# A change to a kernel

A Trainium2 kernel in Tile. Each change is traced through the code before it is run; then its result is given, and at the end why.

## The inputs

From the reference program:

~~~python
D_MODEL = 1024
BATCH = 1
SEQ = 2048
DEPTH = 1
D_MIX = D_MODEL
A_HEADS = 4
A_HEAD_DIM = 128
A_WIDTH = A_HEADS * A_HEAD_DIM
SGU_CHUNK = 128
B_HEADS = 4
B_HEAD_V = 128
B_HEAD_K = 64
B_WIDTH_V = B_HEADS * B_HEAD_V
B_WIDTH_K = B_HEADS * B_HEAD_K
GATE_RANK = 16
GATE_TAU = 16.0
GLA_CHUNK = 64
OFF_U = 0
OFF_V = OFF_U + A_WIDTH
OFF_Q = OFF_V + A_WIDTH
OFF_K = OFF_Q + B_WIDTH_K
OFF_BV = OFF_K + B_WIDTH_K
OFF_G = OFF_BV + B_WIDTH_V
OFF_LR = OFF_G + B_WIDTH_V
D_IN = OFF_LR + GATE_RANK
D_FF = 2816
CONV_K = 3
EPS = 1e-6
kernel_name = "hybrid_sgu_gla_convffn_block"
_first_inputs = setup_inputs
_narrow_inputs = setup_inputs
~~~

The reference program's inputs, by name, type and shape:

~~~text
x: float32 [1, 2048, 1024]
norm_mix_pre: float32 [1, 1024]
w_in: float32 [1, 1024, 2576]
sgu_ln_g: float32 [1, 512]
sgu_ln_b: float32 [1, 512]
sgu_w_s: float32 [1, 4, 128, 128]
sgu_b: float32 [1, 4, 128]
gla_w_gk: float32 [1, 16, 256]
gla_b_gk: float32 [1, 256]
gla_norm_g: float32 [1, 128]
w_out: float32 [1, 1024, 1024]
norm_mix_post: float32 [1, 1024]
norm_ffn_pre: float32 [1, 1024]
w_up: float32 [1, 1024, 5632]
conv_w: float32 [1, 3, 5632]
conv_b: float32 [1, 5632]
w_down: float32 [1, 2816, 1024]
norm_ffn_post: float32 [1, 1024]
~~~

## The kernel

This version passes the check below.

~~~python
from contextlib import ExitStack
import concourse.bass as bass
from concourse import mybir
from concourse.masks import make_identity
from concourse._compat import with_exitstack
F32 = mybir.dt.float32
F32R = mybir.dt.float32r
BF16 = mybir.dt.bfloat16
U32 = mybir.dt.uint32
AF = mybir.ActivationFunctionType
ALU = mybir.AluOpType
AX = mybir.AxisListType
PSUM = bass.MemoryType.PSUM
DRAM = bass.MemoryType.DRAM
P = 128
D = 1024
S = 2048
KT = D // P
T = 512
NB = S // T
TT = T // P
NH = 4
EPS = 1e-6
DFF = 2816
NPAIR = DFF // P
LEVELS = (64, 32, 16, 8, 4, 2, 1)
GROUPS = ((0, 6), (6, 12), (12, 18), (18, 22))
TAU = 16.0
@with_exitstack
def layer_kernel(ctx, tc, x, w_ch, w_gl, w_tk, w_o, w_up, w_dn, w_gk, wsT, cols, conv, rows, sgub,
                 lvl, tri, sel, out):
    nc = tc.nc
    V, A, G, PE = nc.vector, nc.scalar, nc.gpsimd, nc.tensor
    const = ctx.enter_context(tc.tile_pool(name="const", bufs=1))
    com = ctx.enter_context(tc.tile_pool(name="com", bufs=2))
    pp = ctx.enter_context(tc.tile_pool(name="pp", bufs=4, space=PSUM))
    dram = ctx.enter_context(tc.tile_pool(name="dram", bufs=1, space=DRAM))
    def bank(name, acc=False):
        return pp.tile([P, 512], F32, tag="acc" if acc else "ps", name=name)
    mix_d = [dram.tile([T, D], F32, tag=f"mix{b}", name=f"mix{b}") for b in range(NB)]
    ident = const.tile([P, P], F32, name="ident")
    make_identity(nc, ident)
    col_sb = const.tile([P, 32], F32, name="col_sb")
    nc.scalar.dma_start(out=col_sb, in_=cols)
    c_pre, c_ffn = col_sb[:, 0:8], col_sb[:, 8:16]
    c_lng, c_gk, c_gn = col_sb[:, 16:20], col_sb[:, 20:22], col_sb[:, 22:23]
    mhalf = const.tile([P, 8], F32, name="mhalf")
    V.memset(mhalf, -0.5)
    def split_lo(eng, lo, full, hi):
        eng.tensor_tensor(out=lo, in0=full, in1=hi.bitcast(F32), op=ALU.subtract)
    wcount = [0]
    def weight(src, n, name, eng=None):
        raw = com.tile([P, 1056], F32, tag="wraw", name=f"r{name}", bufs=2)
        nc.sync.dma_start(out=raw[:, :n], in_=src)
        hi = com.tile([P, 1056], F32R, tag="whi", name=f"h{name}", bufs=3)
        lo = com.tile([P, 1056], F32R, tag="wlo", name=f"l{name}", bufs=3)
        A.copy(out=hi[:, :n], in_=raw[:, :n])
        wcount[0] += 1
        split_lo(G if wcount[0] % 2 else V, lo[:, :n], raw[:, :n], hi[:, :n])
        return hi, lo
    def rstd_of(ms, n, inv, name):
        r = com.tile([P, 8], F32, tag="rstd", name=name, bufs=8)
        V.tensor_scalar(out=r[:, :n], in0=ms, scalar1=inv, scalar2=EPS, op0=ALU.mult, op1=ALU.add)
        G.tensor_tensor(out=r[:, :n], in0=r[:, :n], in1=mhalf[:, :n], op=ALU.pow)
        return r
    def sumsq(src, name):
        junk = com.tile([P, D], BF16, tag="junk", name=f"j{name}", bufs=1)
        ss = com.tile([P, 1], F32, tag="ss", name=f"s{name}", bufs=8)
        A.activation(out=junk, in_=src, func=AF.Square, accum_out=ss)
        return ss
    def to_channels(xt, gcol, name):
        hi, lo = [], []
        for kt in range(KT):
            ps = bank(f"{name}t{kt}")
            for t in range(TT):
                PE.transpose(out=ps[:, t * P:(t + 1) * P], in_=xt[t][:, kt * P:(kt + 1) * P],
                             identity=ident)
            a = com.tile([P, T], F32R, tag="hhi", name=f"{name}hi{kt}", bufs=KT)
            b = com.tile([P, T], F32R, tag="hlo", name=f"{name}lo{kt}", bufs=KT)
            A.activation(out=a, in_=ps, func=AF.Identity, scale=gcol[:, kt:kt + 1])
            V.scalar_tensor_tensor(out=b, in0=ps, scalar=gcol[:, kt:kt + 1], in1=a.bitcast(F32),
                                   op0=ALU.mult, op1=ALU.subtract)
            hi.append(a)
            lo.append(b)
        return hi, lo
    def chan_mm(ps, hi, lo, hh, hl, m=P):
        for kt in range(KT):
            sl = slice(kt * m, (kt + 1) * m)
            PE.matmul(ps, lhsT=hi[:, sl], rhs=hh[kt], start=(kt == 0), stop=False)
            PE.matmul(ps, lhsT=hi[:, sl], rhs=hl[kt], start=False, stop=False)
            PE.matmul(ps, lhsT=lo[:, sl], rhs=hh[kt], start=False, stop=(kt == KT - 1))
    def token_steps(srcs, kper, n, hh, hl, name, done):
        nk = kper * len(srcs)
        ps = [bank(f"{name}a{t}", acc=True) for t in range(TT)]
        for i, src in enumerate(srcs):
            hi, lo = weight(src, kper * n, f"{name}w{i}")
            for t in range(TT):
                for j in range(kper):
                    kt = i * kper + j
                    a = hh[kt][:, t * P:(t + 1) * P]
                    b = hl[kt][:, t * P:(t + 1) * P]
                    sl = slice(j * n, (j + 1) * n)
                    PE.matmul(ps[t][:, :n], lhsT=a, rhs=hi[:, sl], start=(kt == 0), stop=False)
                    PE.matmul(ps[t][:, :n], lhsT=a, rhs=lo[:, sl], start=False, stop=False)
                    PE.matmul(ps[t][:, :n], lhsT=b, rhs=hi[:, sl], start=False, stop=(kt == nk - 1))
                if i == len(srcs) - 1:
                    done(t, ps[t])
            yield
    def run(steps):
        for _ in steps:
            pass
    def weave(main, side, ratio):
        side = iter(side)
        due = 0.0
        for _ in main:
            due += ratio
            while due >= 1.0:
                next(side, None)
                due -= 1.0
        run(side)
    def mix_phase(mp, late):
        one = mp.enter_context(tc.tile_pool(name="one", bufs=1))
        w1 = mp.enter_context(tc.tile_pool(name="w1", bufs=2))
        wg_sb = one.tile([16, 256], F32, name="wg_sb")
        nc.scalar.dma_start(out=wg_sb, in_=w_gk)
        sel_sb = one.tile([P, 2], F32, name="sel_sb")
        nc.scalar.dma_start(out=sel_sb, in_=sel)
        lvl_sb = one.tile([P, len(LEVELS) * 64], U32, name="lvl_sb")
        nc.scalar.dma_start(out=lvl_sb, in_=lvl)
        ws_sb = one.tile([P, NH, P], F32, name="ws_sb")
        nc.scalar.dma_start(out=ws_sb, in_=wsT)
        tri_sb = one.tile([P, P], F32, name="tri_sb")
        nc.scalar.dma_start(out=tri_sb, in_=tri)
        ch_sb = one.tile([P, NH, P], F32, name="ch_sb")
        nc.scalar.dma_start(out=ch_sb, in_=sgub.partition_broadcast(P))
        def sgu_consts():
            lnb = w1.tile([P, 512], F32, tag="u", name="lnb")
            nc.scalar.dma_start(out=lnb, in_=rows[2, 0:512].partition_broadcast(P))
            V.tensor_tensor(out=ws_sb, in0=ws_sb, in1=tri_sb.unsqueeze(1).to_broadcast([P, NH, P]),
                            op=ALU.mult)
            ps = bank("chps")
            for h in range(NH):
                PE.matmul(ps[:, h * P:(h + 1) * P], lhsT=lnb[:, h * P:(h + 1) * P], rhs=ws_sb[:, h, :],
                          start=True, stop=True)
            V.tensor_tensor(out=ch_sb, in0=ch_sb, in1=ps.rearrange("p (h t) -> p h t", h=NH), op=ALU.add)
        ones = one.tile([P, P], F32, name="ones")
        V.memset(ones, 1.0)
        state = one.tile([P, 2, 256], F32, name="state")
        V.memset(state, 0.0)
        attn = []
        for i in range(2):
            t = one.tile([P, 2, 2, 2, P], F32, name=f"attn{i}")
            G.memset(t, 0.0)
            attn.append(t)
        klow = []
        for i in range(2):
            t = one.tile([P, 2, 256], F32, name=f"klow{i}")
            G.memset(t, 0.0)
            klow.append(t)
        def mix_in(b, prev):
            n = f"b{b}"
            xt = []
            for t in range(TT):
                xa = com.tile([P, D], F32, tag="xin", name=f"{n}x{t}", bufs=4)
                r0 = b * T + t * P
                nc.sync.dma_start(out=xa, in_=x[r0:r0 + P, :])
                ss = sumsq(xa, f"{n}x{t}")
                r = rstd_of(ss, 1, 1.0 / D, f"{n}r{t}")
                V.tensor_scalar(out=xa, in0=xa, scalar1=r[:, 0:1], scalar2=None, op0=ALU.mult)
                xt.append(xa)
            hh, hl = to_channels(xt, c_pre, n)
            lrT_ps = bank(f"{n}lrT")
            lr = w1.tile([P, TT, 16], F32, tag="lr", name=f"{n}lr", bufs=1)
            vb = [w1.tile([P, 512], F32, tag="vb", name=f"{n}vb{t}", bufs=4) for t in range(TT)]
            def evac_lr(t, ps):
                V.tensor_copy(out=lr[:, t, :], in_=ps[:, 0:16])
                A.copy(out=vb[t][:, 0:248], in_=ps[:, 16:264])
            run(token_steps([w_gl[0, i] for i in range(2)], 4, 264, hh, hl, f"{n}g0", evac_lr))
            for t in range(TT):
                PE.transpose(out=lrT_ps[0:16, t * P:(t + 1) * P], in_=lr[:, t, :], identity=ident)
            lrT = w1.tile([16, T], F32, tag="z", name=f"{n}lrT", bufs=1)
            V.tensor_copy(out=lrT, in_=lrT_ps[0:16, :])
            cum = w1.tile([P, 2, T], F32, tag="cum", name=f"{n}cum", bufs=1)
            for ht in range(2):
                zp = bank(f"{n}z{ht}")
                PE.matmul(zp, lhsT=wg_sb[:, ht * P:(ht + 1) * P], rhs=lrT, start=True, stop=True)
                e = w1.tile([P, T], F32, tag="lv", name=f"{n}ze{ht}", bufs=4)
                m = w1.tile([P, T], F32, tag="lv", name=f"{n}zm{ht}", bufs=4)
                A.activation(out=e, in_=zp, func=AF.Abs, bias=c_gk[:, ht:ht + 1])
                V.tensor_scalar(out=m, in0=zp, scalar1=c_gk[:, ht:ht + 1], scalar2=0.0,
                                op0=ALU.add, op1=ALU.min)
                A.activation(out=e, in_=e, func=AF.Exp, scale=-1.0)
                A.activation(out=e, in_=e, func=AF.Ln, bias=1.0)
                V.tensor_tensor(out=m, in0=m, in1=e, op=ALU.subtract)
                for c in range(TT):
                    cs = slice(c * P, (c + 1) * P)
                    V.tensor_tensor_scan(out=cum[:, ht, cs], data0=ones, data1=m[:, cs], initial=0.0,
                                         op0=ALU.mult, op1=ALU.add)
            qT = w1.tile([P, 2, T], F32, tag="qT", name=f"{n}q", bufs=1)
            kT = w1.tile([P, 2, T], F32, tag="kT", name=f"{n}k", bufs=1)
            for i in range(4):
                hi, lo = weight(w_ch[i], D, f"{n}qk{i}")
                ps = bank(f"{n}qk{i}")
                chan_mm(ps, hi, lo, hh, hl)
                if i < 2:
                    A.activation(out=qT[:, i, :], in_=ps, func=AF.Copy, scale=0.125)
                else:
                    A.copy(out=kT[:, i - 2, :], in_=ps)
            run(token_steps([w_gl[1, i] for i in range(2)], 4, 264, hh, hl, f"{n}g1",
                            lambda t, ps: A.copy(out=vb[t][:, 248:512], in_=ps[:, 0:264])))
            oh = [late.tile([P, T], F32R, tag="ohi", name=f"{n}oh{h}", bufs=4) for h in range(NH)]
            ol = [late.tile([P, T], F32R, tag="olo", name=f"{n}ol{h}", bufs=4) for h in range(NH)]
            ohb = late.tile([P, NH, T], F32R, tag="ohb", name=f"{n}ohb", bufs=1)
            olb = late.tile([P, NH, T], F32R, tag="olb", name=f"{n}olb", bufs=1)
            sg = [w1.tile([P, 512], F32, tag="sg", name=f"{n}sg{t}", bufs=4) for t in range(TT)]
            if b == 0:
                sgu_consts()
            def side():
                if prev is not None:
                    yield from mix_out(b - 1, *prev)
                def gate(t, ps):
                    A.activation(out=sg[t], in_=ps, func=AF.Abs)
                    A.activation(out=sg[t], in_=sg[t], func=AF.Exp, scale=-1.0)
                    A.activation(out=sg[t], in_=sg[t], func=AF.Ln, bias=1.0)
                    V.scalar_tensor_tensor(out=sg[t], in0=ps, scalar=0.0, in1=sg[t], op0=ALU.min,
                                           op1=ALU.subtract)
                    A.activation(out=sg[t], in_=sg[t], func=AF.Exp)
                    V.tensor_tensor(out=sg[t], in0=sg[t], in1=ps, op=ALU.mult)
                yield from token_steps([w_tk[0, i] for i in range(4)], 2, 512, hh, hl, f"{n}g", gate)
                va = [w1.tile([P, 512], F32, tag="va", name=f"{n}va{t}", bufs=4) for t in range(TT)]
                def norm_va(t, ps):
                    v = va[t]
                    A.activation(out=v, in_=ps, func=AF.Gelu)
                    st = w1.tile([P, 6], F32, tag="bns", name=f"{n}st{t}", bufs=4)
                    mv = w1.tile([P, 2], F32, tag="bna", name=f"{n}mv{t}", bufs=4)
                    V.bn_stats(out=st, in_=v)
                    V.bn_aggr(out=mv, in_=st)
                    r = rstd_of(mv[:, 1:2], 1, 1.0, f"{n}lr{t}")
                    V.tensor_scalar(out=v, in0=v, scalar1=mv[:, 0:1], scalar2=r[:, 0:1],
                                    op0=ALU.subtract, op1=ALU.mult)
                yield from token_steps([w_tk[1, i] for i in range(4)], 2, 512, hh, hl, f"{n}va", norm_va)
                for h in range(NH):
                    hi, lo = weight(w_ch[4 + h], D, f"{n}u{h}")
                    ps = bank(f"{n}u{h}")
                    chan_mm(ps, hi, lo, hh, hl)
                    u = w1.tile([P, T], F32, tag="u", name=f"{n}u{h}")
                    A.activation(out=u, in_=ps, func=AF.Gelu)
                    zp = bank(f"{n}sz{h}")
                    for t in range(TT):
                        PE.matmul(zp[:, t * P:(t + 1) * P], lhsT=va[t][:, h * P:(h + 1) * P],
                                  rhs=ws_sb[:, h, :], start=True, stop=True)
                    z = w1.tile([P, T], F32, tag="z", name=f"{n}zs{h}", bufs=1)
                    V.scalar_tensor_tensor(out=z.rearrange("p (c t) -> p c t", c=TT),
                                           in0=zp.rearrange("p (c t) -> p c t", c=TT),
                                           scalar=c_lng[:, h:h + 1],
                                           in1=ch_sb[:, h:h + 1, :].to_broadcast([P, TT, P]),
                                           op0=ALU.mult, op1=ALU.add)
                    V.tensor_tensor(out=z, in0=z, in1=u, op=ALU.mult)
                    A.copy(out=oh[h], in_=z)
                    split_lo(V, ol[h], z, oh[h])
                    yield
            def main():
                for hb in range(2):
                    yield from gla_half(b, hb, cum, qT, kT, vb, sg, ohb, olb, state, attn[hb], klow,
                                        lvl_sb, sel_sb, w1)
            weave(main(), side(), 1.5 if prev is not None else 0.8)
            return oh + [ohb[:, h, :] for h in range(NH)], ol + [olb[:, h, :] for h in range(NH)]
        def mix_out(b, oh, ol):
            n = f"b{b}"
            for half in range(2):
                def evac(t, ps):
                    m = late.tile([P, 512], F32, tag="mo", name=f"{n}mo{t}", bufs=2)
                    if t % 2:
                        V.tensor_copy(out=m, in_=ps)
                    else:
                        A.copy(out=m, in_=ps)
                    nc.scalar.dma_start(out=mix_d[b][t * P:(t + 1) * P, half * 512:(half + 1) * 512],
                                        in_=m)
                yield from token_steps([w_o[half, i] for i in range(4)], 2, 512, oh, ol,
                                       f"{n}mx{half}", evac)
        prev = None
        for b in range(NB):
            prev = mix_in(b, prev)
        return mix_out(NB - 1, *prev)
    def gla_half(b, hb, cum, qT, kT, vb, sg, ohb, olb, state, attn, klow, lvl_sb, sel_sb, w1):
        n = f"b{b}h{hb}"
        tok = slice(hb * 256, (hb + 1) * 256)
        B, q, k = cum[:, :, tok], qT[:, :, tok], kT[:, :, tok]
        eb = w1.tile([P, 2, 256], F32, tag="eb", name=f"{n}eb", bufs=1)
        A.activation(out=eb, in_=B, func=AF.Exp, scale=1.0 / TAU)
        last = w1.tile([P, 2, 2], F32, tag="last", name=f"{n}last")
        V.tensor_copy(out=last, in_=eb.rearrange("p a (c t) -> p a c t", c=2)[:, :, :, P - 1])
        V.tensor_tensor(out=eb, in0=eb, in1=q, op=ALU.mult)
        B4 = B.rearrange("p a (c t) -> p a c t", c=2)
        kd = w1.tile([P, 2, 256], F32, tag="lv", name=f"{n}kd", bufs=4)
        V.tensor_tensor(out=kd.rearrange("p a (c t) -> p a c t", c=2),
                        in0=B4[:, :, :, P - 1:P].to_broadcast([P, 2, 2, P]), in1=B4, op=ALU.subtract)
        A.activation(out=kd, in_=kd, func=AF.Exp, scale=1.0 / TAU)
        V.tensor_tensor(out=kd, in0=kd, in1=k, op=ALU.mult)
        kps = bank(f"{n}kps")
        for c in range(2):
            for ht in range(2):
                o = (c * 2 + ht) * P
                PE.transpose(out=kps[:, o:o + P], in_=kd[:, ht, c * P:(c + 1) * P], identity=ident)
        kdec = w1.tile([P, 512], F32, tag="kdec", name=f"{n}kdec", bufs=1)
        A.copy(out=kdec, in_=kps)
        qk = w1.tile([P, 2, 256], F32, tag="lv", name=f"{n}qk", bufs=4)
        V.tensor_tensor(out=qk, in0=q, in1=k, op=ALU.mult)
        dps = bank(f"{n}dps")
        for c in range(2):
            for ht in range(2):
                o = c * 4 + ht * 2
                PE.matmul(dps[:, o:o + 2], lhsT=qk[:, ht, c * P:(c + 1) * P], rhs=sel_sb,
                          start=True, stop=True)
        dg = w1.tile([P, 8], F32, tag="dg", name=f"{n}dg")
        V.tensor_copy(out=dg, in_=dps[:, 0:8])
        yield
        for li, s in enumerate(LEVELS):
            g = 256 // (2 * s)
            gc = P // (2 * s)
            def view(ap):
                return ap.rearrange("p a (g two s) -> p a g two s", two=2, s=s)
            Bv = view(B)
            e = w1.tile([P, 2, 256], F32, tag="lv", name=f"{n}e{s}", bufs=4)
            ev = view(e)
            ref = Bv[:, :, :, 0, s - 1:s].to_broadcast([P, 2, g, s])
            V.tensor_tensor(out=ev[:, :, :, 1, :], in0=Bv[:, :, :, 1, :], in1=ref, op=ALU.subtract)
            V.tensor_tensor(out=ev[:, :, :, 0, :], in0=ref, in1=Bv[:, :, :, 0, :], op=ALU.subtract)
            A.activation(out=e, in_=e, func=AF.Exp, scale=1.0 / TAU)
            qu = w1.tile([P, 2, P], F32, tag="qu", name=f"{n}qu{s}", bufs=2)
            V.tensor_tensor(out=qu.rearrange("p a (g s) -> p a g s", s=s), in0=view(q)[:, :, :, 1, :],
                            in1=ev[:, :, :, 1, :], op=ALU.mult)
            kl = klow[li % 2]
            V.tensor_tensor(out=view(kl)[:, :, :, 0, :], in0=view(k)[:, :, :, 0, :],
                            in1=ev[:, :, :, 0, :], op=ALU.mult)
            mk = lvl_sb[:, li * 64:(li + 1) * 64].rearrange("p (g s) -> p g s", s=s)
            pss = [bank(f"{n}lv{s}{par}") for par in range(2)]
            for c in range(2):
                for ht in range(2):
                    for par in range(2):
                        r = slice(par * 64, par * 64 + 64)
                        o = (c * 2 + ht) * 64
                        PE.matmul(pss[par][:, o:o + 64], lhsT=kl[r, ht, c * P:(c + 1) * P],
                                  rhs=qu[r, ht, c * 64:(c + 1) * 64], start=True, stop=True)
            for par in range(2):
                av = attn[:, par].rearrange("p c a (g two s) -> p (c a) g two s", two=2, s=s)
                V.copy_predicated(out=av[:, :, :, 1, :], mask=mk.unsqueeze(1).to_broadcast([P, 4, gc, s]),
                                  data=pss[par][:, 0:256].rearrange("p (x g s) -> p x g s", x=4, s=s))
            yield
        os = []
        for c in range(2):
            t = hb * 2 + c
            ops = bank(f"{n}o{c}")
            for ht in range(2):
                PE.matmul(ops[:, ht * 256:(ht + 1) * 256], lhsT=eb[:, ht, c * P:(c + 1) * P],
                          rhs=state[:, ht, :], start=True, stop=False)
                for par in range(2):
                    h = ht * 2 + par
                    hs = slice(h * P, (h + 1) * P)
                    PE.matmul(ops[:, hs], lhsT=attn[:, par, c, ht, :], rhs=vb[t][:, hs],
                              start=False, stop=(par == 1))
            sps = bank(f"{n}s{c}")
            for h in range(NH):
                r = slice((h % 2) * 64, (h % 2) * 64 + 64)
                o = c * 256 + h * 64
                PE.matmul(sps[r, (h // 2) * P:(h // 2 + 1) * P], lhsT=kdec[:, o:o + 64],
                          rhs=vb[t][:, h * P:(h + 1) * P], start=True, stop=True)
            for h in range(NH):
                ht, r = h // 2, slice((h % 2) * 64, (h % 2) * 64 + 64)
                st = state[r, ht, (h % 2) * P:(h % 2 + 1) * P]
                V.scalar_tensor_tensor(out=st, in0=st, scalar=last[r, ht, c:c + 1],
                                       in1=sps[r, ht * P:(ht + 1) * P], op0=ALU.mult, op1=ALU.add)
            o = w1.tile([P, 512], F32, tag="o", name=f"{n}os{c}")
            for h in range(NH):
                hs = slice(h * P, (h + 1) * P)
                V.scalar_tensor_tensor(out=o[:, hs], in0=vb[t][:, hs],
                                       scalar=dg[:, c * 4 + h:c * 4 + h + 1], in1=ops[:, hs],
                                       op0=ALU.mult, op1=ALU.add)
            os.append(o)
            yield
        for c in range(2):
            t = hb * 2 + c
            o = os[c]
            sq = w1.tile([P, P], BF16, tag="sq", name=f"{n}sq{c}", bufs=1)
            ss = w1.tile([P, 4], F32, tag="os", name=f"{n}oss{c}")
            for h in range(NH):
                A.activation(out=sq, in_=o[:, h * P:(h + 1) * P], func=AF.Square,
                             accum_out=ss[:, h:h + 1])
            rr = rstd_of(ss, 4, 1.0 / P, f"{n}orr{c}")
            for h in range(NH):
                hs = slice(h * P, (h + 1) * P)
                V.scalar_tensor_tensor(out=o[:, hs], in0=o[:, hs], scalar=rr[:, h:h + 1],
                                       in1=sg[t][:, hs], op0=ALU.mult, op1=ALU.mult)
            yield
        for c in range(2):
            t = hb * 2 + c
            tp = bank(f"{n}ot{c}")
            for h in range(NH):
                hs = slice(h * P, (h + 1) * P)
                PE.transpose(out=tp[:, hs], in_=os[c][:, hs], identity=ident)
            tsl = slice(t * P, (t + 1) * P)
            tp3 = tp.rearrange("p (h t) -> p h t", h=NH)
            A.activation(out=ohb[:, :, tsl], in_=tp3, func=AF.Identity, scale=c_gn)
            V.scalar_tensor_tensor(out=olb[:, :, tsl], in0=tp3, scalar=c_gn,
                                   in1=ohb[:, :, tsl].bitcast(F32), op0=ALU.mult, op1=ALU.subtract)
        yield
    def ffn_phase(fp, mix_rest, late):
        w2 = fp.enter_context(tc.tile_pool(name="w2", bufs=2))
        gpost = w2.tile([P, D], F32, name="gpost", bufs=1)
        gfin = w2.tile([P, D], F32, name="gfin", bufs=1)
        nc.scalar.dma_start(out=gpost, in_=rows[0].partition_broadcast(P))
        nc.scalar.dma_start(out=gfin, in_=rows[1].partition_broadcast(P))
        cv = w2.tile([P, 44, 4], F32, name="cv", bufs=1)
        nc.scalar.dma_start(out=cv, in_=conv)
        halo = w2.tile([P, 44, 2], F32, name="halo", bufs=1)
        V.memset(halo, 0.0)
        def conv_tile(ps, i, y):
            def w(j):
                return cv[:, i, j:j + 1]
            A.activation(out=y, in_=ps, func=AF.Identity, scale=w(2), bias=w(3))
            V.scalar_tensor_tensor(out=y[:, 1:T], in0=ps[:, 0:T - 1], scalar=w(1), in1=y[:, 1:T],
                                   op0=ALU.mult, op1=ALU.add)
            V.scalar_tensor_tensor(out=y[:, 2:T], in0=ps[:, 0:T - 2], scalar=w(0), in1=y[:, 2:T],
                                   op0=ALU.mult, op1=ALU.add)
            V.scalar_tensor_tensor(out=y[:, 0:1], in0=halo[:, i, 1:2], scalar=w(1), in1=y[:, 0:1],
                                   op0=ALU.mult, op1=ALU.add)
            V.scalar_tensor_tensor(out=y[:, 0:2], in0=halo[:, i, :], scalar=w(0), in1=y[:, 0:2],
                                   op0=ALU.mult, op1=ALU.add)
            V.tensor_copy(out=halo[:, i, :], in_=ps[:, T - 2:T])
        def prologue(b):
            n = f"f{b}"
            x1, xt = [], []
            for t in range(TT):
                xa = w2.tile([P, D], F32, tag="x1", name=f"{n}x{t}", bufs=8)
                r0 = b * T + t * P
                nc.sync.dma_start(out=xa, in_=x[r0:r0 + P, :])
                m = com.tile([P, D], F32, tag="xin", name=f"{n}m{t}", bufs=4)
                nc.sync.dma_start(out=m, in_=mix_d[b][t * P:(t + 1) * P, :])
                ss = sumsq(m, f"{n}m{t}")
                r = rstd_of(ss, 1, 1.0 / D, f"{n}mr{t}")
                V.scalar_tensor_tensor(out=m, in0=m, scalar=r[:, 0:1], in1=gpost, op0=ALU.mult,
                                       op1=ALU.mult)
                V.tensor_tensor(out=xa, in0=xa, in1=m, op=ALU.add)
                ss = sumsq(xa, f"{n}x{t}")
                r = rstd_of(ss, 1, 1.0 / D, f"{n}xr{t}")
                xs = m
                V.tensor_scalar(out=xs, in0=xa, scalar1=r[:, 0:1], scalar2=None, op0=ALU.mult)
                x1.append(xa)
                xt.append(xs)
            return x1, xt
        ahead = prologue(0)
        hT = to_channels(ahead[1], c_ffn, "f0")
        run(mix_rest)
        late.close()
        w3 = fp.enter_context(tc.tile_pool(name="w3", bufs=2, side="right"))
        for b in range(NB):
            n = f"f{b}"
            x1, (hh, hl) = ahead[0], hT
            acc = [w3.tile([P, D], F32, tag="acc", name=f"{n}acc{t}", bufs=4) for t in range(TT)]
            for gi, (j0, j1) in enumerate(GROUPS):
                fh, fl = [], []
                for j in range(j0, j1):
                    ys = []
                    for part, i in ((0, j), (1, j + NPAIR)):
                        hi, lo = weight(w_up[i], D, f"{n}u{i}")
                        ps = bank(f"{n}u{i}")
                        chan_mm(ps, hi, lo, hh, hl)
                        y = w2.tile([P, T], F32, tag=f"y{part}", name=f"{n}y{i}", bufs=2)
                        conv_tile(ps, i, y)
                        ys.append(y)
                    A.activation(out=ys[0], in_=ys[0], func=AF.Gelu_apprx_tanh)
                    V.tensor_tensor(out=ys[0], in0=ys[0], in1=ys[1], op=ALU.mult)
                    a = w3.tile([P, T], F32R, tag="fhi", name=f"{n}fh{j}", bufs=8)
                    l = w3.tile([P, T], F32R, tag="flo", name=f"{n}fl{j}", bufs=8)
                    A.copy(out=a, in_=ys[0])
                    split_lo(V, l, ys[0], a)
                    fh.append(a)
                    fl.append(l)
                if gi == len(GROUPS) - 2 and b + 1 < NB:
                    ahead = prologue(b + 1)
                if gi == len(GROUPS) - 1 and b + 1 < NB:
                    hT = to_channels(ahead[1], c_ffn, f"f{b + 1}")
                for half in range(2):
                    hs = slice(half * 512, (half + 1) * 512)
                    def add(t, ps):
                        if gi == 0:
                            A.copy(out=acc[t][:, hs], in_=ps)
                        else:
                            V.tensor_tensor(out=acc[t][:, hs], in0=acc[t][:, hs], in1=ps, op=ALU.add)
                    run(token_steps([w_dn[half, (j0 + 2 * i) // 2] for i in range((j1 - j0) // 2)], 2,
                                    512, fh, fl, f"{n}d{gi}{half}", add))
            for t in range(TT):
                ss = sumsq(acc[t], f"{n}o{t}")
                r = rstd_of(ss, 1, 1.0 / D, f"{n}or{t}")
                V.scalar_tensor_tensor(out=acc[t], in0=acc[t], scalar=r[:, 0:1], in1=gfin,
                                       op0=ALU.mult, op1=ALU.mult)
                G.tensor_tensor(out=acc[t], in0=acc[t], in1=x1[t], op=ALU.add)
                r0 = b * T + t * P
                nc.scalar.dma_start(out=out[r0:r0 + P, :], in_=acc[t])
    fp = ctx.enter_context(ExitStack())
    late = ExitStack()
    lp = late.enter_context(tc.tile_pool(name="late", bufs=2, side="right"))
    with ExitStack() as mp:
        rest = mix_phase(mp, lp)
    ffn_phase(fp, rest, late)
def _arrays(inp):
    import numpy as np
    def c(a):
        return np.ascontiguousarray(a)
    f = {k: np.asarray(v)[0] for k, v in inp.items()}
    w_in = f["w_in"]
    def chan(w, starts):
        return np.stack([w[:, s:s + P].reshape(-1, P, P).transpose(1, 0, 2).reshape(P, -1)
                         for s in starts])
    def tok(w, per):
        k, n = w.shape
        return w.reshape(k // (P * per), per, P, n).transpose(0, 2, 1, 3).reshape(k // (P * per), P, per * n)
    gl = np.concatenate([w_in[:, 2560:2576], w_in[:, 1536:2048]], axis=1)
    cols = np.zeros((P, 32), np.float32)
    cols[:, 0:8] = f["norm_mix_pre"].reshape(8, P).T
    cols[:, 8:16] = f["norm_ffn_pre"].reshape(8, P).T
    cols[:, 16:20] = f["sgu_ln_g"].reshape(4, P).T
    cols[:, 20:22] = f["gla_b_gk"].reshape(2, P).T
    cols[:, 22:23] = f["gla_norm_g"].reshape(1, P).T
    conv = np.concatenate([f["conv_w"], f["conv_b"][None]], axis=0)
    rows = np.zeros((3, D), np.float32)
    rows[0] = f["norm_mix_post"]
    rows[1] = f["norm_ffn_post"]
    rows[2, :512] = f["sgu_ln_b"]
    lvl = np.zeros((P, len(LEVELS), 64), np.uint32)
    for li, s in enumerate(LEVELS):
        for i in range(64):
            g = i // s
            lvl[g * 2 * s:g * 2 * s + s, li, i] = 1
    sel = np.zeros((P, 2), np.float32)
    sel[:64, 0] = 1.0
    sel[64:, 1] = 1.0
    return {
        "x": f["x"],
        "w_ch": chan(w_in, [1024, 1152, 1280, 1408, 0, 128, 256, 384]),
        "w_gl": np.stack([tok(gl[:, 0:264], 4), tok(gl[:, 264:528], 4)]),
        "w_tk": np.stack([tok(w_in[:, 2048:2560], 2), tok(w_in[:, 512:1024], 2)]),
        "w_o": np.stack([tok(f["w_out"][:, :512], 2), tok(f["w_out"][:, 512:], 2)]),
        "w_up": chan(f["w_up"], [i * P for i in range(44)]),
        "w_dn": np.stack([tok(f["w_down"][:, :512], 2), tok(f["w_down"][:, 512:], 2)]),
        "w_gk": f["gla_w_gk"],
        "wsT": f["sgu_w_s"].transpose(2, 0, 1),
        "cols": cols,
        "conv": conv.reshape(4, 44, P).transpose(2, 1, 0),
        "rows": rows,
        "sgub": f["sgu_b"],
        "lvl": lvl.reshape(P, -1),
        "tri": np.triu(np.ones((P, P), np.float32)),
        "sel": sel,
    }
def kernel(**inputs):
    import numpy as np
    import concourse.bacc as bacc
    import concourse.tile as tile
    from concourse.bass_utils import run_bass_kernel_spmd
    nc = bacc.Bacc("TRN2", target_bir_lowering=False, num_devices=1)
    arrays, args = {}, []
    for name, a in _arrays(inputs).items():
        a = np.ascontiguousarray(a)
        arrays["in_" + name] = a
        args.append(nc.dram_tensor("in_" + name, a.shape, mybir.dt.from_np(a.dtype),
                                   kind="ExternalInput").ap())
    args.append(nc.dram_tensor("out_0", (S, D), F32, kind="ExternalOutput").ap())
    with tile.TileContext(nc) as tc:
        layer_kernel(tc, *args)
    r = run_bass_kernel_spmd(nc, [arrays], core_ids=[0])
    return r.results[0]["out_0"].reshape(1, S, D)
~~~

## The check

Each version is built for the chip and then run in the instruction-level simulator with its race detector on. The run must end, and the outputs must be finite and agree with the reference within bounds. A version can fail by a data race, a semaphore race, a deadlock, NaN or inf, wrong values, a read of memory that it has not written, or a refusal by the build. The simulator fills memory that was never written with NaN and refuses most reads of bytes that still belong to an earlier tile. Tile gives a tile its slot at its first write; tiles of one tag take their slots in the order in which the code first writes them, while other ready work may be reordered; a deadlock over slots is found when the kernel is built. The race detector takes semaphore waits and drains, with what follows from them, as order. Queue order serves between TensorE's matmuls and transposes, except in the row-tile case below; on another engine it does not order a compute instruction's write after an earlier compute instruction's read, whatever the distance. It also counts as data races, when nothing orders them, two engines on one PSUM bank and 32-partition quadrant, reads included; two matmuls from different row tiles of one tiling mode into one bank and quadrant; and two Pool instructions in which different Q7 cores both read or both write the same 16 partitions, the cores being counted from each operand's start partition. A wait on an engine's compute instruction covers its earlier compute instructions. Most reads of SBUF or PSUM bytes last written under another tensor's name are refused, padding included.

## Change 1, to the kernel above

~~~diff
--- before.py
+++ after.py
@@ -149,9 +149,14 @@
         V.memset(state, 0.0)
         attn = []
         for i in range(2):
-            t = one.tile([P, 2, 2, 2, P], F32, name=f"attn{i}")
+            t = one.tile([P, 2, NH, P], F32, name=f"attn{i}")
             G.memset(t, 0.0)
             attn.append(t)
+        qup = []
+        for i in range(2):
+            t = one.tile([P, 2, 2, P], F32, name=f"qup{i}")
+            G.memset(t, 0.0)
+            qup.append(t)
         klow = []
         for i in range(2):
             t = one.tile([P, 2, 256], F32, name=f"klow{i}")
@@ -181,6 +186,7 @@
             lrT = w1.tile([16, T], F32, tag="z", name=f"{n}lrT", bufs=1)
             V.tensor_copy(out=lrT, in_=lrT_ps[0:16, :])
             cum = w1.tile([P, 2, T], F32, tag="cum", name=f"{n}cum", bufs=1)
+            ms, es = [], []
             for ht in range(2):
                 zp = bank(f"{n}z{ht}")
                 PE.matmul(zp, lhsT=wg_sb[:, ht * P:(ht + 1) * P], rhs=lrT, start=True, stop=True)
@@ -190,12 +196,16 @@
                 V.tensor_scalar(out=m, in0=zp, scalar1=c_gk[:, ht:ht + 1], scalar2=0.0,
                                 op0=ALU.add, op1=ALU.min)
                 A.activation(out=e, in_=e, func=AF.Exp, scale=-1.0)
-                A.activation(out=e, in_=e, func=AF.Ln, bias=1.0)
-                V.tensor_tensor(out=m, in0=m, in1=e, op=ALU.subtract)
+                ms.append(m)
+                es.append(e)
+            for ht in range(2):
+                A.activation(out=es[ht], in_=es[ht], func=AF.Ln, bias=1.0)
+            for ht in range(2):
+                V.tensor_tensor(out=ms[ht], in0=ms[ht], in1=es[ht], op=ALU.subtract)
                 for c in range(TT):
                     cs = slice(c * P, (c + 1) * P)
-                    V.tensor_tensor_scan(out=cum[:, ht, cs], data0=ones, data1=m[:, cs], initial=0.0,
-                                         op0=ALU.mult, op1=ALU.add)
+                    V.tensor_tensor_scan(out=cum[:, ht, cs], data0=ones, data1=ms[ht][:, cs],
+                                         initial=0.0, op0=ALU.mult, op1=ALU.add)
             qT = w1.tile([P, 2, T], F32, tag="qT", name=f"{n}q", bufs=1)
             kT = w1.tile([P, 2, T], F32, tag="kT", name=f"{n}k", bufs=1)
             for i in range(4):
@@ -206,8 +216,8 @@
                     A.activation(out=qT[:, i, :], in_=ps, func=AF.Copy, scale=0.125)
                 else:
                     A.copy(out=kT[:, i - 2, :], in_=ps)
-            run(token_steps([w_gl[1, i] for i in range(2)], 4, 264, hh, hl, f"{n}g1",
-                            lambda t, ps: A.copy(out=vb[t][:, 248:512], in_=ps[:, 0:264])))
+            def evac_v(t, ps):
+                A.copy(out=vb[t][:, 248:512], in_=ps[:, 0:264])
             oh = [late.tile([P, T], F32R, tag="ohi", name=f"{n}oh{h}", bufs=4) for h in range(NH)]
             ol = [late.tile([P, T], F32R, tag="olo", name=f"{n}ol{h}", bufs=4) for h in range(NH)]
             ohb = late.tile([P, NH, T], F32R, tag="ohb", name=f"{n}ohb", bufs=1)
@@ -216,17 +226,12 @@
             if b == 0:
                 sgu_consts()
             def side():
+                def gate(t, ps):
+                    A.activation(out=sg[t], in_=ps, func=AF.Silu)
+                yield from token_steps([w_gl[1, i] for i in range(2)], 4, 264, hh, hl, f"{n}g1", evac_v)
+                yield from token_steps([w_tk[0, i] for i in range(4)], 2, 512, hh, hl, f"{n}g", gate)
                 if prev is not None:
                     yield from mix_out(b - 1, *prev)
-                def gate(t, ps):
-                    A.activation(out=sg[t], in_=ps, func=AF.Abs)
-                    A.activation(out=sg[t], in_=sg[t], func=AF.Exp, scale=-1.0)
-                    A.activation(out=sg[t], in_=sg[t], func=AF.Ln, bias=1.0)
-                    V.scalar_tensor_tensor(out=sg[t], in0=ps, scalar=0.0, in1=sg[t], op0=ALU.min,
-                                           op1=ALU.subtract)
-                    A.activation(out=sg[t], in_=sg[t], func=AF.Exp)
-                    V.tensor_tensor(out=sg[t], in0=sg[t], in1=ps, op=ALU.mult)
-                yield from token_steps([w_tk[0, i] for i in range(4)], 2, 512, hh, hl, f"{n}g", gate)
                 va = [w1.tile([P, 512], F32, tag="va", name=f"{n}va{t}", bufs=4) for t in range(TT)]
                 def norm_va(t, ps):
                     v = va[t]
@@ -260,10 +265,13 @@
                     split_lo(V, ol[h], z, oh[h])
                     yield
             def main():
+                pend = []
                 for hb in range(2):
-                    yield from gla_half(b, hb, cum, qT, kT, vb, sg, ohb, olb, state, attn[hb], klow,
-                                        lvl_sb, sel_sb, w1)
-            weave(main(), side(), 1.5 if prev is not None else 0.8)
+                    yield from gla_half(b, hb, cum, qT, kT, vb, sg, ohb, olb, state, attn[hb], klow, qup,
+                                        lvl_sb, sel_sb, w1, pend)
+                pend.pop()()
+                yield
+            weave(main(), side(), 0.85 if prev is not None else 0.7)
             return oh + [ohb[:, h, :] for h in range(NH)], ol + [olb[:, h, :] for h in range(NH)]
         def mix_out(b, oh, ol):
             n = f"b{b}"
@@ -282,7 +290,7 @@
         for b in range(NB):
             prev = mix_in(b, prev)
         return mix_out(NB - 1, *prev)
-    def gla_half(b, hb, cum, qT, kT, vb, sg, ohb, olb, state, attn, klow, lvl_sb, sel_sb, w1):
+    def gla_half(b, hb, cum, qT, kT, vb, sg, ohb, olb, state, attn, klow, qup, lvl_sb, sel_sb, w1, pend):
         n = f"b{b}h{hb}"
         tok = slice(hb * 256, (hb + 1) * 256)
         B, q, k = cum[:, :, tok], qT[:, :, tok], kT[:, :, tok]
@@ -316,6 +324,9 @@
         V.tensor_copy(out=dg, in_=dps[:, 0:8])
         yield
         for li, s in enumerate(LEVELS):
+            if li == 4 and pend:
+                pend.pop()()
+                yield
             g = 256 // (2 * s)
             gc = P // (2 * s)
             def view(ap):
@@ -327,25 +338,25 @@
             V.tensor_tensor(out=ev[:, :, :, 1, :], in0=Bv[:, :, :, 1, :], in1=ref, op=ALU.subtract)
             V.tensor_tensor(out=ev[:, :, :, 0, :], in0=ref, in1=Bv[:, :, :, 0, :], op=ALU.subtract)
             A.activation(out=e, in_=e, func=AF.Exp, scale=1.0 / TAU)
-            qu = w1.tile([P, 2, P], F32, tag="qu", name=f"{n}qu{s}", bufs=2)
-            V.tensor_tensor(out=qu.rearrange("p a (g s) -> p a g s", s=s), in0=view(q)[:, :, :, 1, :],
-                            in1=ev[:, :, :, 1, :], op=ALU.mult)
+            qu = qup[li % 2]
+            for par in range(2):
+                r = slice(par * 64, par * 64 + 64)
+                (G if par else V).tensor_tensor(
+                    out=qu[r, :, par, :].rearrange("p a (g s) -> p a g s", s=s),
+                    in0=view(q)[r, :, :, 1, :], in1=ev[r, :, :, 1, :], op=ALU.mult)
             kl = klow[li % 2]
             V.tensor_tensor(out=view(kl)[:, :, :, 0, :], in0=view(k)[:, :, :, 0, :],
                             in1=ev[:, :, :, 0, :], op=ALU.mult)
             mk = lvl_sb[:, li * 64:(li + 1) * 64].rearrange("p (g s) -> p g s", s=s)
-            pss = [bank(f"{n}lv{s}{par}") for par in range(2)]
+            ps = bank(f"{n}lv{s}")
             for c in range(2):
                 for ht in range(2):
-                    for par in range(2):
-                        r = slice(par * 64, par * 64 + 64)
-                        o = (c * 2 + ht) * 64
-                        PE.matmul(pss[par][:, o:o + 64], lhsT=kl[r, ht, c * P:(c + 1) * P],
-                                  rhs=qu[r, ht, c * 64:(c + 1) * 64], start=True, stop=True)
-            for par in range(2):
-                av = attn[:, par].rearrange("p c a (g two s) -> p (c a) g two s", two=2, s=s)
-                V.copy_predicated(out=av[:, :, :, 1, :], mask=mk.unsqueeze(1).to_broadcast([P, 4, gc, s]),
-                                  data=pss[par][:, 0:256].rearrange("p (x g s) -> p x g s", x=4, s=s))
+                    o = (c * 2 + ht) * P
+                    PE.matmul(ps[:, o:o + P], lhsT=kl[:, ht, c * P:(c + 1) * P],
+                              rhs=qu[:, ht, :, c * 64:(c + 1) * 64], start=True, stop=True)
+            av = attn.rearrange("p c h (g two s) -> p (c h) g two s", two=2, s=s)
+            V.copy_predicated(out=av[:, :, :, 1, :], mask=mk.unsqueeze(1).to_broadcast([P, 8, gc, s]),
+                              data=ps.rearrange("p (x g s) -> p x g s", x=8, s=s))
             yield
         os = []
         for c in range(2):
@@ -357,7 +368,7 @@
                 for par in range(2):
                     h = ht * 2 + par
                     hs = slice(h * P, (h + 1) * P)
-                    PE.matmul(ops[:, hs], lhsT=attn[:, par, c, ht, :], rhs=vb[t][:, hs],
+                    PE.matmul(ops[:, hs], lhsT=attn[:, c, h, :], rhs=vb[t][:, hs],
                               start=False, stop=(par == 1))
             sps = bank(f"{n}s{c}")
             for h in range(NH):
@@ -392,18 +403,19 @@
                 V.scalar_tensor_tensor(out=o[:, hs], in0=o[:, hs], scalar=rr[:, h:h + 1],
                                        in1=sg[t][:, hs], op0=ALU.mult, op1=ALU.mult)
             yield
-        for c in range(2):
-            t = hb * 2 + c
-            tp = bank(f"{n}ot{c}")
-            for h in range(NH):
-                hs = slice(h * P, (h + 1) * P)
-                PE.transpose(out=tp[:, hs], in_=os[c][:, hs], identity=ident)
-            tsl = slice(t * P, (t + 1) * P)
-            tp3 = tp.rearrange("p (h t) -> p h t", h=NH)
-            A.activation(out=ohb[:, :, tsl], in_=tp3, func=AF.Identity, scale=c_gn)
-            V.scalar_tensor_tensor(out=olb[:, :, tsl], in0=tp3, scalar=c_gn,
-                                   in1=ohb[:, :, tsl].bitcast(F32), op0=ALU.mult, op1=ALU.subtract)
-        yield
+        def finish():
+            for c in range(2):
+                t = hb * 2 + c
+                tp = bank(f"{n}ot{c}")
+                for h in range(NH):
+                    hs = slice(h * P, (h + 1) * P)
+                    PE.transpose(out=tp[:, hs], in_=os[c][:, hs], identity=ident)
+                tsl = slice(t * P, (t + 1) * P)
+                tp3 = tp.rearrange("p (h t) -> p h t", h=NH)
+                A.activation(out=ohb[:, :, tsl], in_=tp3, func=AF.Identity, scale=c_gn)
+                V.scalar_tensor_tensor(out=olb[:, :, tsl], in0=tp3, scalar=c_gn,
+                                       in1=ohb[:, :, tsl].bitcast(F32), op0=ALU.mult, op1=ALU.subtract)
+        pend.append(finish)
     def ffn_phase(fp, mix_rest, late):
         w2 = fp.enter_context(tc.tile_pool(name="w2", bufs=2))
         gpost = w2.tile([P, D], F32, name="gpost", bufs=1)
~~~

### Trace

1. The hunks in order.
 - `attn{i}` becomes `[P, 2, NH, P]`, same bytes. New `qup{i}` is `[P, 2, 2, P]`, zeroed on Pool.
 - `ms`/`es`: four `lv` tiles are live, and the Ln calls are grouped.
 - `evac_v`: the second value projection moves into `side()`.
 - `side()`: order is now g1, gate (Silu), mix_out, va, u.
 - `main()`: gains `pend`; the ratios become 0.85 and 0.7.
 - `gla_half`: a deferred `finish` is called at `li == 4`. `qu` is written in two partition halves on V and G. One bank replaces the pair, K is 128, and there is one predicated copy. The `attn` index in the output matmul changes.

2. `lv` slots. With bufs=4, the first writes run e0, m0, e1, m1, and the Ln and subtract calls work in place. The next `lv` tile is `kd`, after every scan has been issued. Four slots hold four tiles, so no cycle arises. The scans read `ms[ht][:, cs]`, complete after the subtract.

3. Is `vb[t][:, 248:512]` written before its read? g1 has two sources, and its evacuation comes on side call 2. `gla_half` reads `vb` first in main step 9 (1 for dg, 7 levels, then c=0). After 8 steps at 0.7 the total is 5.6, so 5 side calls have been made. At 0.85 it is 6.8, so 6. The write precedes the read.

4. Is `sg` written before its read? Gate finishes on side call 2+4=6. The read is in main step 11. After 10 steps at 0.7 at least 6 calls are made even with rounding (6.3 at step 9); at 0.85 there are 8. All four `sg` tiles are complete. Their slots were last read in the previous block's main steps, already issued.

5. `ohb`/`olb` have bufs=1. Does the new block write before mix_out(b-1) has read the old? mix_out ends on side call 2+4+8=14. Half 0 of main has 1+7+2+2=12 yields. Half 1: dg is step 13, li 0..3 are steps 14 to 17, and `pend.pop()()` runs in step 18. After 17 steps the total is 17*0.85=14.45, so 14 calls are made; after 16 it was 13. Call 14 carries the last old-`ohb` matmuls and evacuations, so the first new write follows them. This closes with one call exactly. The `ohi` tiles are written only after mix_out within the same generator.

6. `finish` closure. `os` has two `o` slots. Half 0's pair is read in step 18 and half 1's pair first written later. Half 1's finish runs from `pend.pop()()` in `main` before the next block. `hb`, `os` and `n` belong to each call, and `c` is local to `finish`. Both slices of `ohb` are written before mix_out reads them.

7. The merged matmul. `kl[:, ht, ...]` is [128,128], and `qu[:, ht, :, c*64:...]` is [128,2,64], 128 columns. For par=0 the rows 64..127 are zero from the memset; for par=1 rows 0..63 are. So contraction over 128 rows gives each head its own 64-row product. o = (c*2+ht)*128 gives 0,128,256,384, 512 fp32 in total, one bank. Each matmul has start and stop set and disjoint columns. The PSUM page of the Trainium skill says that `first_mm` clears bits and not data, so earlier columns stand. Full rows leave no row-tile conflict.

8. The copy. Column order is c, ht, par, i, which is `(c h)` with h=ht*2+par, matching `attn[:, c, h, :]`. Data, mask and output are all [P,8,gc,s]. For s=64, gc=1; for s=1, gc=64; 8*64=512 each time. The lower-half zeros and predicated positions keep their meaning.

9. Space. `qu` frees 2 KiB and `qup` takes 4 KiB. Bytes per partition: const 672, com 85,248, late 36,864, one 26,376, w1 about 60,400 with 32-byte padding. The sum is about 209,600 against about 212,800. It fits.

10. Silu. ACT reads PSUM and writes fp32 SBUF, legal; the ScalarE page of the Trainium skill lists the function. x*sigmoid(x) equals the removed chain. Each `sg[t]` is fully written.

11. The new Pool access: `(G if par else V).tensor_tensor(out=qu[r, :, par, :]...)`, r = 64..127 on G. All operands are SBUF, so legal. Which cores serve it? The check counts cores from the operand's start partition: start 64 puts cores 0..3 on partitions 64..127. Every other Pool instruction of the mix phase (`split_lo(G ...)`, the pow, the memsets) starts at 0 with 128 partitions, so cores 4..7 serve 64..127. Different cores then read and write the same 16-partition groups, and an order is needed.

12. Is there one? Block 0 weights: g0 takes counts 1,2 and qk 3..6, so g1's first is 7, odd, on G. Main step 1 gives due 0.7; step 2 (li=0) gives 1.4, and side call 1 issues weight 7. Step 3 (li=1) issues the G half of `qup1`. Its waits are `qT` (ACT, long past), `e` (V then ACT Exp) and the memset. Weight 7's `split_lo` on G is consumed only by PE matmuls of g1. The Exp follows weight 7's `A.copy` on ACT, and that copy precedes the split. The V inputs of `e` come from `cum`. `lv` slot release passes through earlier tiles. None of these waits for the split.

13. For li=0, by contrast, the qk splits feed PE, then ACT's `qT`/`kT`, then the Exp, so an order exists. The opening is at li=1 and recurs wherever an odd weight or a pow borders a `qu` half. The GPSIMD page of the Trainium skill says that consecutive Pool instructions are no barrier between cores, so the queue does not close it. The two touch different tiles, so no byte dependency shown would draw a wait.

14. Forecast. Slots, values and shapes hold, with `ohb` the tightest of them. The likely first failure is a data race reported between a full-width Pool split and the Pool half starting at partition 64. The doubt left is whether the builder orders such a pair itself; no printed line does.

Verdict before the run: it fails with a data race (chance of passing: 36 in 100).

### Result

The version passed the check.

## Why change 1 passed

A near version read memory that it had not written, or went out of bounds:

~~~text
RuntimeError: Attempt to read data for sbuf tensor b0sg0_523 (id: 96) accessed memory that's uninitialized
~~~

From that version to this one:

~~~diff
--- before.py
+++ after.py
@@ -272,5 +272,5 @@
                 pend.pop()()
                 yield
-            weave(main(), side(), 0.85 if prev is not None else 0.6)
+            weave(main(), side(), 0.85 if prev is not None else 0.7)
             return oh + [ohb[:, h, :] for h in range(NH)], ol + [olb[:, h, :] for h in range(NH)]
         def mix_out(b, oh, ol):
~~~

The place where the two versions differ is the gate tile in block 0; the single-slot `ohb` in later blocks has less slack, as step 14 said. `V.scalar_tensor_tensor(... in1=sg[t][:, hs] ...)` reads `sg` in code order, and only `side()` writes it, in `gate`. The printed code alone decides the case: every write must be issued before the read.

`gate` runs on side call 2+4=6. In `main`, the dg step is 1, the levels are 2 to 8, the two output steps are 9 and 10, and the norm that reads `sg[0]` is step 11. `weave` must therefore have made six side calls after ten main yields.

- **Ratio 0.6 (near version):** ten additions make 6.0 on paper. `due` is accumulated in floating point with 1.0 subtracted each time, so it stands just under 1.0 after yields 5 and 10. Only five calls have been made, and the norm reads an unwritten tile. This matches the message naming `b0sg0_523`, in block 0, where `prev` is `None`.
- **Ratio 0.7 (this version):** nine yields already give 6.3, so six calls, and rounding at 7.0 cannot matter.

Later blocks use 0.85: eight yields give 6.8, six calls. There, 17 yields give 14.45, so call 14, the last of `mix_out`, precedes the first `finish` in step 18, which writes the single-slot `ohb`. `vb` is also complete, on call 2 before step 9.

The trace in hindsight. Steps 3 to 5 traced the interleaving correctly, and step 4 found the exact `sg` margin. The forecast went wrong through steps 11 to 14. They took the pair `split_lo(G ...)` and the `qu[r, :, par, :]` half starting at partition 64, noted that no byte dependency joins them, and treated the lack of a visible wait as a likely report.

It was assumed that nothing in the build orders such a pair; step 14 itself named that doubt. The passing version has this pair and the simulator reported no race. The printed code does not show whether the builder adds a wait or the schedule supplies one, so the pair is open by the printed lines, and the pass settles nothing about the chip. What the printed code did support was the completed count of steps 3 to 5.

Step 9 has small errors. `com` sums to 85,504 bytes, not 85,248, and `one` with padding to 26,400, not 26,376. With `w1` at 60,352 the total is 209,792 against about 212,800, so the conclusion stands.

To carry over. When a change moves a producer in a generator woven by a ratio, count producer calls before each consumer step, for every ratio and tile. Treat a product that lands exactly on an integer as one call short, because the running float may fall below it.
